# A change to a kernel

A Trainium2 kernel in raw Bass. Each change is traced through the code before it is run; then its result is given, and at the end why.

## The inputs

From the reference program:

~~~python
D_MODEL = 1024
BATCH = 1
SEQ = 256
DEPTH = 1
LRU_WIDTH = 512
LRU_BLOCKS = 8
LRU_BD = LRU_WIDTH // LRU_BLOCKS
LRU_C = 8.0
CONV_W = 4
DIFF_HEADS = 4
DIFF_HD = 64
DIFF_QBLK = 128
SWA_HEADS = 8
SWA_KV_HEADS = 2
SWA_GROUP = SWA_HEADS // SWA_KV_HEADS
SWA_HD = 64
WINDOW = 128
SWA_BLK = WINDOW
N_BRANCHES = 3
BRANCH_WIDTH = 512
REL_BUCKETS = 32
REL_MAX_DIST = 128
N_ATTN_HEADS = DIFF_HEADS + SWA_HEADS
N_EXPERTS = 32
TOP_K = 4
D_FF = 1024
SWIGLU_LIMIT = 7.0
SWIGLU_ALPHA = 1.702
MOE_BLK = 128
NORM_EPS = 1e-6
NEG_INF = -1e30
IN_SPLITS = (LRU_WIDTH, LRU_WIDTH,
             DIFF_HEADS * 2 * DIFF_HD, DIFF_HEADS * 2 * DIFF_HD, DIFF_HEADS * 2 * DIFF_HD,
             SWA_HEADS * SWA_HD, SWA_KV_HEADS * SWA_HD, SWA_KV_HEADS * SWA_HD,
             N_BRANCHES * D_MODEL)
IN_WIDTH = sum(IN_SPLITS)
MEM_LEN = 256
SSM_WIDTH = 512
SSM_GROUP = 16
SSM_GROUPS = SSM_WIDTH // SSM_GROUP
SSM_STATE = 64
DSA_HEADS = 8
DSA_HEAD_DIM = 64
IDX_HEADS = 4
IDX_DIM = 64
def setup_inputs(seed=0):
    out = dict(first_inputs(seed))
    for name, value in second_inputs(seed + 1).items():
        if name != "x":
            out[name + "_2"] = value
    return out
def setup_inputs(seed=0):
    import zlib
    import numpy as np
    out = dict(_drawn_inputs(seed))
    spreads = {}
    factors = {'norm_mix': 3.009,
     'lru_ba': 8.0,
     'lru_bx': 8.0,
     'diff_qnorm': 3.5,
     'diff_knorm': 8.0,
     'diff_subln': 3.221,
     'swa_qnorm': 6.079,
     'swa_knorm': 4.982,
     'swa_sinks': 5.72,
     'b1': 4.225,
     'b2': 5.015,
     'g_mem_2': 8.0,
     'lam_re_2': 200.0,
     'c_re_2': 175.616,
     'g_q_2': 30.292,
     'g_k_2': 28.281,
     'g_qm_2': 8.0,
     'g_km_2': 8.0,
     'b_expert_2': 34.092,
     'lam_im_2': 64.0,
     'log_dt_2': 64.0,
     'b_re_2': 64.0,
     'b_im_2': 64.0,
     'c_im_2': 64.0,
     'w_glu_2': 4.536,
     'g_ffn_2': 6.79,
     'b_group_2': 8.0}
    for name, (base, spread) in spreads.items():
        noise = np.random.default_rng([zlib.crc32(name.encode()), seed]).standard_normal(out[name].shape)
        drawn = base * np.exp(spread * noise) if base else spread * noise
        out[name] = jnp.asarray(drawn.astype(out[name].dtype))
    for name, factor in factors.items():
        out[name] = (out[name] * factor).astype(out[name].dtype)
    return out
~~~

## The kernel

This version passes the check below. Parts that the changes do not touch are left out, as marked.

~~~python
import math
from contextlib import ExitStack
import numpy as np
import concourse.bass as bass
from concourse import mybir
ALU = mybir.AluOpType
ACT = mybir.ActivationFunctionType
F32 = mybir.dt.float32
I32 = mybir.dt.int32
AX = mybir.AxisListType.X
NSLOT = 10
RING = 8
# ... lines 13 to 47 left out
    def wait_ge(self, sem, value):
        if self.met.get(id(sem), 0) < value:
            self.e.wait_ge(sem, value)
            self.met[id(sem)] = value
# ... lines 52 to 59 left out
    def mark(self):
        return (self.sem, self.n)
def bc(ap, axis, shape):
    return ap.unsqueeze(axis).to_broadcast(shape)
# ... lines 64 to 74 left out
def build(nc, a, out, ctx):
    sem = lambda name: ctx.enter_context(nc.semaphore(name))
    s_pe, s_act, s_dve, s_pool = (sem(n) for n in ("s_pe", "s_act", "s_dve", "s_pool"))
    s_w = [sem(f"s_w{i}") for i in range(NSLOT)]
    s_x, s_c, s_c2, s_cv, s_vr, s_b, s_gb, s_g, s_wa = (
        sem(n) for n in ("s_x", "s_c", "s_c2", "s_cv", "s_vr", "s_b", "s_gb", "s_g", "s_wa"))
# ... lines 81 to 88 left out
    small = ctx.enter_context(nc.sbuf_tensor("small", [128, 108], F32))
    psum = ctx.enter_context(nc.psum_tensor("ps", [128, 4096], F32))
    banks = [psum[:, 512 * i:512 * i + 512] for i in range(8)]
    gd = nc.dram_tensor("bias_rows", (12, 384), F32).ap()
    pe, act, dve, pool, got, wts, slot, bank = (Marks(0) for _ in range(8))
    read = Marks((s_pe, 0))
    px, py, psp, pr = Marks(0), Marks(0), Marks(0), Marks(0)
    tables = (pe, act, dve, pool, got, wts, slot, bank, read, px, py, psp, pr)
    def A(off, *shape, part=None):
        n = int(np.prod(shape))
        return cut(ar[:, off:off + n] if part is None else ar[part[0]:part[1], off:off + n], shape)
    def RG_(i, off, *shape):
        n = int(np.prod(shape))
        if i >= RING:
            return A(MORE[i - RING] + off, *shape)
        return cut(ring[:, i * SLOT + off:i * SLOT + off + n], shape)
    def ps(*name):
        return banks[bank[name if len(name) > 1 else name[0]]]
# ... lines 107 to 109 left out
    X, XN, HT, Y, GMo, GFo, KMTo, VMo, CST, VCo, COL = (
        10832, 12880, 14928, 16976, 19024, 20048, 21072, 22096, 23120, 23760, 23888)
    MORE = (GMo, 6736)
    XV, XNV, YV = A(X, 2, 1024), A(XN, 2, 1024), A(Y, 2, 1024)
    HV = A(HT, 8, 256)
    GM, GF = A(GMo, 1024), A(GFo, 1024)
    KMT, VM = A(KMTo, 4, 256), A(VMo, 2, 512)
    ident, j8, ones, iota, upper = (A(CST + 128 * i, 128) for i in range(5))
    VC = A(VCo, 128)
# ... lines 119 to 126 left out
    b_router, sinks, nsink, mod = cols(32), cols(8), cols(8), cols(2, 16)
    A1, A2, cc, sp, spt, halfb = cols(8), cols(8), cols(8), cols(4), cols(4), cols(8)
    lam, g8, ssx, rx = cols(4), cols(1), cols(2), cols(2)
    ssm_, rm = cols(2), cols(2)
    POS = cols(2)
    cg = cols(16)
    craw, gmem = cg[:, 0:8], cg[:, 8:16]
    st_ = [small[:, 16 * i:16 * i + 16] for i in range(2)]
    nrm = small[:, 32:92]
# ... lines 136 to 138 left out
    vecs = [("b_ada0", r8(a["b_ada"][0, 0:2048]), 16),
# ... lines 140 to 143 left out
            ("lam", r8(a["lru_lambda"][0]), 4), ("g_mix", r8(a["g_mix_2"][0]), 8),
            ("g_ffn", r8(a["g_ffn_2"][0]), 8),
            ("d_skip", r8(a["d_skip_2"][0]), 4), ("subln", r8(a["diff_subln"][0]), 1),
            ("g_qm", r8(a["g_qm_2"][0]), 1), ("g_km", r8(a["g_km_2"][0]), 1),
# ... lines 148 to 152 left out
    NROW = row_at[0]
    vcol = lambda name, i=0, n=1: VC[:, rows[name] + i:rows[name] + i + n]
    VR = A(0, 128)
    OH, MK, GS, REL = A(128, 384, part=(0, 32)), A(512, 384, part=(0, 12)), A(896, 384, part=(0, 12)), A(
        1280, 12, part=(0, 32))
    LAMV, LJ = A(1296, 4, 64), A(1552, 2, 64)
# ... lines 159 to 165 left out
    B2, CT = A(HT, 1024, part=(32, 64)), A(HT + 1024, 256, part=(32, 64))
    MRG = [A(GMo + 128 * i, 128) for i in range(2)]
    DQ, DK, DV, SQ = (RG_(4, 1024 * i, 2, 512) for i in range(4))
# ... lines 169 to 181 stand in the diff
    HGR, ATB = A(2048, 8, 64), A(2560, 8, 128)
    ACB, YG_ = A(3584, 4, 256), A(4608, 4, 512)
    SB = A(6656, 1024).rearrange("p (e i b s) -> p e i b s", e=4, i=2, b=2)
# ... lines 185 to 208 left out
    LB = [RG_(3, 512 * i, 4, 128) for i in range(2)]
    LC = [RG_(3, 1024 + 512 * i, 4, 128) for i in range(2)]
    BD = [RG_(3, 2048 + 512 * i, 16, 2, 16) for i in range(2)]
    CR, CI = RG_(3, 3072, 4, 128), RG_(3, 3584, 4, 128)
    U, RT, QM = RG_(6, 0, 4, 256), RG_(6, 1024, 2, 896), RG_(6, 2816, 2, 512)
    S5S = ((ring, 3 * SLOT + 2048, 6 * SLOT + 1024), (ar, XN, Y))
    W5 = [[cut(m[:, o:o + 1024], (4, 256)) for o in (o0, o0 + 1024, o1, o1 + 1024)] for m, o0, o1 in S5S]
    YG, SGT = W5[0][2], W5[0][3]
    TC = RG_(6, 3072, 4, 256)
# ... lines 218 to 228 left out
    w_in, w_in2 = kpn(a["w_in"][0]), kpn(a["w_in_2"][0])
    w_ada = kpn(a["w_ada"][0])
# ... lines 231 to 236 stand in the diff
        held, turn, count = [None] * NSLOT, {}, [0] * NSLOT
        def fetch(name, src, *shape, lane):
            k = turn.get(lane, 0)
            turn[lane] = k + 1
            i = lane[k % len(lane)]
            if held[i] is not None:
                q.wait_ge(done, pe[("free",) + held[i]])
                if held[i][0] in ("w1", "w2"):
                    q.wait_ge(s_px, px[("free",) + held[i]])
                    q.wait_ge(s_py, py[("free",) + held[i]])
            q.e.dma_start(RG_(i, 0, *shape), src).then_inc(sems[i], 16)
            count[i] += 16
            held[i] = tag + name
            slot[tag + name], wts[tag + name] = i, count[i]
        def rest(name, src, *shape):
            q.e.dma_start(RG_(held.index(tag + name), SLOT // 2, *shape), src).then_inc(s_rest, 16)
        return fetch, rest
    def sync(q):
        fetch, rest = fetcher(q, s_w, s_pe)
        d1 = (0, 1, 2, 3)
        def ada(p, h):
            fetch(("ada", p, h), w_ada[:, :, 1024 * p + 512 * h:1024 * p + 512 * h + 512], 8, 512, lane=d1)
        def gate(c):
            fetch(("gate", 1, c), w_in[:, :, 3328 + 512 * c:3840 + 512 * c], 8, 512, lane=d1)
# ... lines 261 to 269 stand in the diff
        for name, c0, n in (("xr", 0, 512), ("gr", 512, 512), ("dq", 1024, 512), ("dk", 1536, 512),
                            ("dv", 2048, 512), ("sq", 2560, 512), ("skv", 3072, 256)):
            fetch((name,), w_in[:, :, c0:c0 + n], 8, n, lane=d1)
# ... lines 273 to 281 left out
        ada(4, 1)
        for h in range(2):
            fetch(("wo", 1, h), kpn(a["w_out"][0])[:, :, HALF(h)], 8, 512, lane=d1)
        ada(5, 0)
        ada(5, 1)
        m1 = (7, 4, 5, 6, 0, 1, 2, 3)
        q.wait_ge(s_pe, pe["br", 1, 1, 1])
        q.wait_ge(s_dve, dve["od"])
        for u in range(NE):
            w1, w2 = a["w1"][0, u], a["w2"][0, u]
            for c in range(4):
                fetch(("w1", u, c), w1[256 * c:256 * c + 256, :].rearrange("(p r) n -> p r n", r=2), 2, 2048,
                      lane=m1)
# ... lines 295 to 300 stand in the diff
            fetch((name,), w_in2[:, :, c0:c0 + n], 8, n, lane=d2)
        q.wait_ge(s_dve, dve["x2", 1])
# ... lines 303 to 306 left out
        got["lam"] = 48
        q.e.dma_start(BR, a["b_re_2"][0].rearrange("(j q) p h -> (q p) j h", q=2)).then_inc(s_bb, 16)
        q.e.dma_start(BI, a["b_im_2"][0].rearrange("(j q) p h -> (q p) j h", q=2)).then_inc(s_bb, 16)
        fetch(("u",), w_in2[:, :, 0:512], 8, 512, lane=d2)
# ... lines 311 to 319 left out
        got["bc"] = k
        def up(n, h, lane):
            w = (a["w_up_ssm_2"], a["w_up_dsa_2"], a["w_up_mem_2"])[n][0]
            fetch(("up", n, h), kpn(w)[:, :, HALF(h)], 4, 512, lane=lane)
        def out2(h, lane):
            fetch(("wo", 2, h), kpn(a["w_out_2"][0])[:, :, HALF(h)], 8, 512, lane=lane)
        for c in range(6):
            fetch(("gate", 2, c), w_in2[:, :, 1988 + 512 * c:2500 + 512 * c], 8, 512, lane=d2)
# ... lines 328 to 361 left out
        for h, tb in ((0, 0), (0, 1), (1, 0), (1, 1)):
            q.wait_ge(s_dve, dve["sum", 2, NE // 4 - 1, 0, tb, h])
            q.e.dma_start(out[0, 128 * tb:128 * tb + 128, HALF(h)], XV[:, tb, HALF(h)]).then_inc(s_out, 16)
        q.wait_ge(s_out, 64)
    class Tensor:
        def __init__(self, t, sems, tag=()):
            self.t, self.sems, self.tag, self.held, self.turn = t, sems, tag, {}, {}
        def claim(self, *name, lane=ALL):
            name = name if len(name) > 1 else name[0]
            k = self.turn.get(lane, 0)
            self.turn[lane] = k + 1
            i = lane[k % len(lane)]
            if i in self.held:
                self.t.wait_ge(*read[self.held[i]])
            self.held[i] = name
            bank[name] = i
            return banks[i]
        def weights(self, *name):
            name = self.tag + name
            self.t.wait_ge(self.sems[slot[name]], wts[name])
            return slot[name]
        def free(self, *name):
            pe[("free",) + self.tag + name] = self.t.n
        def sums(self, o, pairs):
            for i, (l, r) in enumerate(pairs):
                ins = self.t.e.matmul(o, l, r, start=(i == 0), stop=(i == len(pairs) - 1))
            return self.t(ins)
# ... lines 389 to 402 left out
    def tensor_ada(t, w, p, h, lane=ALL):
        W = RG_(w.weights("ada", p, h), 0, 8, 512)
# ... lines 405 to 411 left out
        w.free("ada", p, h)
    def tensor_ada_out(t, w, p, h, lane=ALL):
        b = w.claim("mod", p, h, lane=lane)
        t.wait_ge(s_dve, dve["mr", p, h])
        if p in (2, 5):
            for j in range(4):
                ins = t.e.matmul(b[:, TB(j)], ident[:, 32 * j:32 * j + 1].to_broadcast([128, 128]),
                                 (MR if p == 2 else MRG)[h], start=True, stop=True)
            pe["mod", p, h] = t(ins)
        else:
            pe["mod", p, h] = t(t.e.transpose(b[:, 0:128], MR[h], ident))
    def tensor_start(t, w):
        e = t.e
        t.wait_ge(s_c, 16)
# ... lines 426 to 455 stand in the diff
        for k in ks:
            b = w.claim(name, k)
            for tb in range(2):
                ins = t.e.transpose(b[:, TB(tb)], (XNV if src is None else src)[:, tb, TB(k)], ident)
            pe[name, k] = t(ins)
    def tensor_turned(t, w, name, tb, src):
        t.wait_ge(s_dve, dve["scaled", name, tb])
        for g in range(2):
            b = w.claim(name, tb, g)
            for i in range(4):
                ins = t.e.transpose(b[:, TB(i)], src[:, tb, TB(4 * g + i)], ident)
            pe[name, tb, g] = t(ins)
    def proj_f(t, w, name):
        W = RG_(w.weights(name), 0, 8, 512)
        for f in range(4):
            b = w.claim(name, f)
            pe[name, f] = w.sums(b[:, 0:256], [(W[:, k, TB(f)], HV[:, k, :]) for k in range(8)])
        w.free(name)
    def proj_r(t, w, name, n, after=None):
        W = RG_(w.weights(name), 0, 8, n)
        for tb in range(2):
# ... lines 477 to 479 left out
            pe[name, tb] = w.sums(b[:, 0:n], [(HV[:, k, TB(tb)], W[:, k, :]) for k in range(8)])
        w.free(name)
    def gate_half(t, w, blk, i):
        c, tb, half = i // 4, i // 2 % 2, i % 2
        if half == 0:
            w.claim("gate", blk, c, tb, lane=FILL)
        W = RG_(w.weights("gate", blk, c), 0, 8, 512)
# ... lines 487 to 489 left out
        if half == 1:
            pe["gate", blk, c, tb] = t(ins)
            if tb == 1:
                w.free("gate", blk, c)
    def turned(t, w, name, src, n):
        for c in range(n):
            b = w.claim(name, c, lane=REST)
            for tb in range(2):
                ins = t.e.transpose(b[:, TB(tb)], src[:, tb, TB(c)], ident)
            pe[name, c] = t(ins)
    def turn_p(t, w, blk, u, maps, kc):
        t.wait_ge(s_dve, dve["p", blk, u])
        b = w.claim("pt", blk, u, lane=(6,))
        for n, (i, c) in enumerate([(i, c) for i in maps for c in range(kc)]):
            ins = t.e.transpose(b[:, TB(n)], P[u % 2][:, i, TB(c)], ident)
        pe["pt", blk, u] = t(ins)
    def tensor_dense1(t, w):
        e = t.e
        t.wait_ge(s_dve, dve["xn"])
        tensor_features(t, w, "h1", ks=range(4))
        tensor_ada_out(t, w, 1, 1)
# ... lines 511 to 522 stand in the diff
        t.wait_ge(s_wa, got["wa"])
        for c in range(4):
            t.wait_ge(s_dve, dve["xc", c])
            for i, W in enumerate((WA, WX)):
                b = w.claim("lru", c, i)
                pe["lru", c, i] = w.sums(b[:, 0:256], [(W[:, c, :], XC[:, c, :])])
        proj_r(t, w, "dv", 512)
        proj_r(t, w, "sq", 512)
# ... lines 531 to 596 left out
    def tensor_out(t, w, blk):
# ... lines 598 to 602 left out
        t.wait_ge(s_act, act["mt", blk])
        W = [RG_(w.weights("wo", blk, h), 0, 8, 512) for h in range(2)]
        for tb in range(2):
# ... lines 606 to 614 left out
    TL1, TL2, HL, YL = (4, 5, 6), (3, 4, 5), (0, 1, 2), (6, 7)
# ... lines 616 to 641 left out
    def tensor_route(t, w, m, W, n, cap):
        b = w.claim("rt", m)
        t.wait_ge((s_rt, s_r2)[m - 1], got["rt", m])
# ... lines 645 to 670 left out
    def turned_picks(t, b, u, passes):
        for i, n in enumerate(passes):
            for tb in range(2):
                ins = t.e.transpose(b[:, TB(2 * i + tb)], SWB[:, n, tb, :, :].rearrange("p d s -> p (d s)"), ident)
        return ins
    def gather_pair(t, w, b, p, h, ks):
        e = 2 * p % 4
        for k in ks:
            n = w.sums(b[:, TB(k)], [(XNV[:, tb, TB(4 * h + k)], SB[:, e:e + 2, 0, tb, :]) for tb in range(2)])
        return n
    def gather_weights(t, w, u, lane):
        b = w.claim("swt", 2, u, lane=lane)
        t.wait_ge(s_dve, dve["sel", 2, u])
        for tb in range(2):
            ins = t.e.transpose(b[:, TB(tb)], SWB2[:, 0, tb, :], ident)
        pe["swt", 2, u] = t(ins)
    def gather_rows(t, w, u, lane):
        t.wait_ge(s_dve, dve["pick", 2, u])
        t.wait_ge(s_act, act["rows", 2])
        for h in range(2):
            b = w.claim("hg", 2, u, h, lane=lane)
            for k in range(4):
                pe["hg", 2, u, h, k] = w.sums(b[:, TB(k)], [(XNV[:, tb, TB(4 * h + k)], SB2[u % 2][:, tb, :])
# ... lines 694 to 697 left out
    def spread(t, w, u, lane):
        t.wait_ge(s_act, act["yg", 2, u, 0])
        for tb in range(2):
# ... lines 701 to 706 stand in the diff
        t.wait_ge(s_dve, dve["pick", 1, 1])
        t.wait_ge(s_act, act["rows", 1])
# ... lines 709 to 759 left out
        for u in range(NE):
# ... lines 761 to 876 left out
            px["l2", u] = x.n
            py["l2", u] = y.n
# ... lines 879 to 884 stand in the diff
        for tb in range(2):
            tensor_turned(t, w, "h3", tb, XNV)
        t.wait_ge(s_ssm, got["lam"])
        b = w.claim("lr")
        e.transpose(b[:, 0:16], lr, ident[0:16, 0:16])
        pe["lr"] = t(e.transpose(b[:, 16:32], li, ident[0:16, 0:16]))
        proj_r(t, w, "kqi", 452, "h3")
        proj_r(t, w, "q2", 512)
        def index(tb):
            for pr in range(2):
                for i in range(2):
                    r = slice(64 * i, 64 * i + 64)
                    b = w.claim("ix", tb, pr, i, lane=REST)
                    pe["ix", tb, pr, i] = w.sums(b[:, 0:256], [(QIT[r, pr, TB(tb)], KIT[r, :])])
# ... lines 899 to 913 left out
        for i in range(2):
# ... lines 915 to 920 left out
            t.wait_ge(s_bc, got["bc"])
# ... lines 922 to 1006 left out
        W = RG_(w.weights("glu"), 0, 4, 512)
# ... lines 1008 to 1092 left out
    def sync_past1(q):
        p_pe, p_act, p_dve, p_w = past_sems[0]
        with Region(q, 1, None) as r:
            r.e.dma_start(B1P, a["b1"][0]).then_inc(s_pb, 16)
            fetch, _ = fetcher(r, p_w, p_pe, ("past1",))
# ... lines 1098 to 1102 left out
    def sync_past2(q):
        p_pe, p_act, p_dve, p_w = past_sems[1]
        with Region(q, 2, None) as r:
            fetch, _ = fetcher(r, p_w, p_pe, ("past2",))
# ... lines 1107 to 1246 left out
    def mean_root(v, ss, width, name):
        dve["ms", name] = v(v.own.tensor_scalar(ss, ss, 1.0 / width, 1e-6, ALU.mult, ALU.add))
        v.wait_ge(s_act, act["root", name])
    def scaled_rows(v, dst, src, r):
        for tb in range(2):
            n = v(v.own.tensor_scalar(dst[:, tb, :], src[:, tb, :], r[:, tb:tb + 1], None, ALU.mult))
        return n
    def scaled_block(v, name, tb, dst, src):
        ss, r = ssx[:, tb:tb + 1], rx[:, tb:tb + 1]
        v.wait_ge(s_act, act["sq", name, tb])
# ... lines 1257 to 1273 left out
    def features(v, name, dst, A_, B_):
        for k in range(8):
            v.wait_ge(s_pe, pe[name, k])
            b = ps(name, k)[:, 0:256]
            if B_ is None:
                n = v(v.own.tensor_scalar(dst[:, k, :], b, A_[:, k:k + 1], None, ALU.mult))
            else:
                n = v(v.own.tensor_scalar(dst[:, k, :], b, A_[:, k:k + 1], B_[:, k:k + 1], ALU.mult, ALU.add))
            read[name, k] = v.mark()
        dve[name] = n
    def turned_v(v, name, dst, n, gain, after=None):
        for c in range(n):
            v.wait_ge(s_pe, pe[name, c] if after is None else after)
            k = v(v.own.tensor_scalar(dst[:, c, :], ps(name, c)[:, 0:256], gain, None, ALU.mult))
            read[name, c] = v.mark()
        return k
# ... lines 1290 to 1293 left out
    def vector_ada_out(v, p, h):
        v.wait_ge(s_pe, pe["mod", p, h])
        b = ps("mod", p, h)
        if p in (2, 5):
            v.wait_ge(s_gb, 32)
            g = (GM if p == 2 else GF)[:, HALF(h)]
            v(v.own.tensor_tensor(g, b[:, :], g, ALU.add))
        else:
            c = (p % 3) * 8 + 4 * h
            v(v.own.tensor_tensor(mod[:, p // 3, c:c + 4], b[:, 0:128:32],
                                  vcol("b_ada0" if p < 3 else "b_ada3", c, 4), ALU.add))
        read["mod", p, h] = v.mark()
    def vector_scale(v, A_, nm, p):
        v(v.own.scalar_tensor_tensor(out=A_, in0=mod[:, p, 8:16], scalar=1.0, in1=vcol(nm, 0, 8),
                                     op0=ALU.add, op1=ALU.mult))
    def vector_start(v):
        v.wait_ge(s_pe, pe["cg"])
        dve["cg"] = v(v.own.tensor_copy(cg, ps("cg")[:, 0:16]))
        read["cg"] = v.mark()
        v.wait_ge(s_act, act["c"])
# ... lines 1314 to 1350 stand in the diff
        vector_scale(v, A1, "norm_mix", 0)
    def vector_constants(v):
        v(v.own.tensor_scalar(halfb, vcol("ba", 0, 8), 0.5, None, ALU.mult))
        dve["halfb"] = v.n
        v.wait_ge(s_act, act["spt"])
        v(v.own.tensor_scalar(sp, vcol("lam", 0, 4), -1.0, 0.0, ALU.mult, ALU.max))
        v(v.own.tensor_tensor(sp, sp, spt, ALU.add))
        v(v.own.tensor_scalar(sp, sp, -4.0, None, ALU.mult))
        v(v.own.tensor_tensor(lam[:, 2:3], lam[:, 0:1], lam[:, 1:2], ALU.subtract))
        v(v.own.tensor_scalar(lam[:, 3:4], lam[:, 2:3], -1.0, -LAMBDA_INIT, ALU.mult, ALU.add))
        v(v.own.tensor_scalar(g8, vcol("subln"), 1.0 - LAMBDA_INIT, None, ALU.mult))
    def vector_softmax(v, blk, u, nk, scale, sink):
        st = st_[u % 2]
        v.wait_ge(s_pe, pe["s", blk, u])
        if blk == 1:
            n = u % 4
            bias = (bc(R[:, n, 0:nk][:, ::-1], 1, [128, 2, nk]) if u < 8 else
# ... lines 1368 to 1372 left out
            v(v.own.scalar_tensor_tensor(out=biased, in0=pair(1, u)[:, :, 0:nk], scalar=scale, in1=bias,
# ... lines 1374 to 1376 left out
            v(v.own.tensor_reduce(st[:, 0:2], biased, AX, ALU.max))
            scale = 1.0
        else:
            v(v.own.tensor_reduce(st[:, 0:2], pair(blk, u)[:, :, 0:nk], AX, ALU.max))
        if sink is None:
            dve["nb", blk, u] = v(v.own.tensor_scalar(st[:, 2:4], st[:, 0:2], -scale, None, ALU.mult))
        else:
            v(v.own.scalar_tensor_tensor(out=st[:, 2:4], in0=st[:, 0:2], scalar=-scale, in1=nsink[:, sink:sink + 2],
                                         op0=ALU.mult, op1=ALU.min))
            dve["nb", blk, u] = v(v.own.tensor_tensor(st[:, 8:10], sinks[:, sink:sink + 2], st[:, 2:4], ALU.add))
    def vector_weights(v, blk, u, nk, sink):
# ... lines 1388 to 1391 left out
        v(v.own.reciprocal(st[:, 6:8], st[:, 4:6]))
        for i in range(2):
            n = v(v.own.tensor_scalar(p[:, i, 0:nk], p[:, i, 0:nk], st[:, 6 + i:7 + i], None, ALU.mult))
# ... lines 1395 to 1402 stand in the diff
            v(v.own.tensor_scalar(x, XR[:, c, :], vcol("conv_w", 12 + c), vcol("conv_b", c), ALU.mult, ALU.add))
            for tap in range(3):
                d = 3 - tap
                dve_n = v(v.own.scalar_tensor_tensor(out=x[:, d:256], in0=XR[:, c, 0:256 - d],
                                                     scalar=vcol("conv_w", tap * 4 + c), in1=x[:, d:256],
# ... lines 1408 to 1410 left out
        v(v.own.scalar_tensor_tensor(out=XR, in0=XR, scalar=1.0, in1=bc(sp, 2, [128, 4, 256]),
                                     op0=ALU.add, op1=ALU.mult))
        dve["rg"] = v.n
        v(v.own.scalar_tensor_tensor(out=XC, in0=IG, scalar=1.0, in1=XC, op0=ALU.add, op1=ALU.mult))
        v.wait_ge(s_act, act["aa"])
        v(v.own.tensor_tensor(IG, AA, AA, ALU.mult))
        dve["mult"] = v(v.own.scalar_tensor_tensor(out=XR, in0=IG, scalar=1.0, in1=XR, op0=ALU.add, op1=ALU.mult))
        junk = A(Y, 32, 64)
        v.wait_ge(s_act, act["dk"])
        v(v.own.tensor_tensor(junk, DQK, DQK, ALU.mult))
        v(v.own.tensor_reduce(nrm[:, 0:32], junk, AX, ALU.add))
# ... lines 1422 to 1425 left out
        v(v.own.tensor_reduce(nrm[:, 32:48], junk[:, 0:16, :], AX, ALU.add))
        v(v.own.tensor_tensor(junk[:, 0:4, :], sk3, sk3, ALU.mult))
        v(v.own.tensor_reduce(nrm[:, 48:52], junk[:, 0:4, :], AX, ALU.add))
# ... lines 1429 to 1486 left out
        o3, j3 = (z.rearrange("p b (h w) -> p (b h) w", w=128) for z in (OTK, RG_(5, 2048, 2, 512)))
# ... lines 1488 to 1500 left out
        for tb in range(2):
# ... lines 1502 to 1531 left out
        v(v.own.scalar_tensor_tensor(out=RK, in0=rk, scalar=1.0, in1=SEL[m - 1], op0=ALU.add, op1=ALU.mult))
# ... lines 1533 to 1581 left out
    def vector_spread(v, u):
        order = [(tb, h) for tb in range(2) for h in range(2)]
        if u == NE // 4 - 1:
            order = [(tb, h) for h in range(2) for tb in range(2)]
        for tb, h in order:
            v.wait_ge(s_pe, pe["sp", 2, u, 0, tb, h])
            o = XV[:, tb, HALF(h)]
            dve["sum", 2, u, 0, tb, h] = v(v.own.tensor_tensor(o, ps("sp", 2, u, 0, tb, h)[:, :], o, ALU.add))
            read["sp", 2, u, 0, tb, h] = v.mark()
    def vector_quarters(v, u):
        v.wait_ge(s_pe, pe["sp", 1, u])
        v.wait_ge(s_ps, psp[u])
        for tb in range(2):
            for h in range(2):
                o, b = YV[:, tb, HALF(h)], ps("sp", 1, u, 2 * tb + h)[:, :]
                if u == 0:
                    v(v.own.tensor_copy(o, b))
# ... lines 1599 to 1604 stand in the diff
        v(v.own.memset(E, LOW))
        v.wait_ge(s_pe, pe["rt", 1, 1])
        v.wait_ge(s_b, got["b"])
        b = ps("rt", 1)[:, 0:128].rearrange("p (b n) -> p b n", b=2)[:, :, 0:32]
        v(v.own.tensor_tensor(E[:, :, 0:32], b, bc(b_router, 1, [128, 2, 32]), ALU.add))
        read["rt", 1] = v.mark()
        for tb in range(2):
# ... lines 1612 to 1614 left out
        for tb in range(2):
# ... lines 1616 to 1619 left out
        v(v.own.tensor_reduce(SM, CMB, AX, ALU.add))
        v(v.own.reciprocal(SM, SM))
        dve["cmb", 1] = v(v.own.tensor_tensor(CMB, CMB, bc(SM, 2, [128, 2, 32]), ALU.mult))
# ... lines 1623 to 1636 left out
        for u in range(NE):
# ... lines 1638 to 1644 left out
            for n in range(4):
# ... lines 1646 to 1661 left out
                    v.wait_ge(s_py, py["at", u - 1, 3])
                o = ACB[:, n, :].rearrange("p (r q) -> p q r", r=2)
                dve["ac", u, n] = v(v.own.tensor_tensor(o, lin.rearrange("p (q r) -> p q r", r=2),
# ... lines 1665 to 1670 stand in the diff
        v(v.own.tensor_scalar(k, k, MAGIC, None, ALU.add))
        v(v.own.tensor_scalar(k, k, MAGIC, None, ALU.subtract))
        for cst in (C1, C2, C3):
            v(v.own.scalar_tensor_tensor(out=ang, in0=k, scalar=-cst, in1=ang, op0=ALU.mult, op1=ALU.add))
        return v(v.own.tensor_scalar(ang, ang, 3.1415925, -3.1415925, ALU.min, ALU.max))
    def vector_dense2(v):
        for tb in range(2):
            v(v.own.tensor_tensor(YV[:, tb, :], YV[:, tb, :], GF, ALU.mult))
            dve["x2", tb] = v(v.own.tensor_tensor(XV[:, tb, :], XV[:, tb, :], YV[:, tb, :], ALU.add))
        for tb in range(2):
            scaled_block(v, "h3", tb, XNV, XV)
        for tb in range(2):
            features_block(v, "h3", tb, vcol("g_mix", 0, 8), None)
# ... lines 1684 to 1697 left out
        v.wait_ge(s_pos, got["pos"])
        v(v.own.tensor_copy(PR, PRI.bitcast(I32)))
        own = KD
        v(v.own.tensor_tensor(own, PR.rearrange("p (b q) -> p b q", b=2), bc(ident, 1, [128, 2, 128]), ALU.mult))
        v(v.own.tensor_reduce(POS, own, AX, ALU.add))
        for tb in range(2):
# ... lines 1704 to 1735 left out
        def rotate(h0, n):
            lo, hi = r4[:, :, h0:h0 + n, 0:32], r4[:, :, h0:h0 + n, 32:64]
            w1, w2 = (NJ[:, 896 * i:896 * i + 64 * n].rearrange("p (b h w) -> p b h w", b=2, w=32) for i in range(2))
            cs, sn = (bc(z, 2, [128, 2, n, 32]) for z in (CS, SN))
            v(v.own.tensor_tensor(w1, lo, sn, ALU.mult))
            v(v.own.tensor_tensor(w2, hi, sn, ALU.mult))
            v(v.own.tensor_tensor(lo, lo, cs, ALU.mult))
            v(v.own.tensor_tensor(lo, lo, w2, ALU.subtract))
            v(v.own.tensor_tensor(hi, hi, cs, ALU.mult))
            v(v.own.tensor_tensor(hi, hi, w1, ALU.add))
# ... lines 1746 to 1755 left out
        ss = nrm[:, 16:34]
# ... lines 1757 to 1798 left out
        def turn_in(c):
            m, o0, o1 = S5S[c % 2]
            step = (o1 - o0) // 256
# ... lines 1802 to 1877 left out
        for tb in range(2):
# ... lines 1879 to 1886 left out
    def vector_moe2(v):
# ... lines 1888 to 1891 left out
        v.wait_ge(s_r2, got["rt", 2])
# ... lines 1893 to 1896 left out
        for tb in range(2):
# ... lines 1898 to 1900 left out
        for tb in range(2):
# ... lines 1902 to 1908 left out
        for tb in range(2):
# ... lines 1910 to 1914 left out
        for tb in range(2):
# ... lines 1916 to 1951 left out
    def root(s, ss, name):
        s.wait_ge(s_dve, dve["ms", name])
        act["root", name] = s(s.own.activation(ss, ss, ACT.Sqrt))
    def root_block(s, name, tb, ready, junk):
        s.wait_ge(s_dve, ready)
        act["sq", name, tb] = s(s.own.activation(junk[:, tb, :], XV[:, tb, :], ACT.Square,
                                                 accum_out=ssx[:, tb:tb + 1]))
        root(s, ssx[:, tb:tb + 1], (name, tb))
    def squares(s, name, src, junk, ss):
        for tb in range(2):
            n = s(s.own.activation(junk[:, tb, :], src[:, tb, :], ACT.Square, accum_out=ss[:, tb:tb + 1]))
        act["sq", name] = n
    def scalar_start(s):
        e = s.e
        e.dma_start(CGR[0:8, :], r8(a["c"][0])).then_inc(s_cv, 16)
# ... lines 1967 to 1978 stand in the diff
            for o in range(0, 128, width):
# ... lines 1980 to 1985 stand in the diff
        few = [(REL, a["rel_bias"]), (OH, a["consts"][0:32, 384:768]), (MK, a["consts"][0:12, 768:1152]),
               (b_router, a["b_router"][0:1, :].partition_broadcast(128)),
               (LAMV, a["diff_lambda"][0:1].partition_broadcast(128)),
               (sinks, a["swa_sinks"][0:1, :].partition_broadcast(128))]
        for dst, src in few:
            e.dma_start(dst, src).then_inc(s_b, 16)
        got["b"] = 16 * len(few)
        s.wait_ge(s_pool, pool["wax"])
        k = 0
        for W, nm in ((WA, "lru_wa"), (WX, "lru_wx")):
            for hf in range(2):
                r = slice(64 * hf, 64 * hf + 64)
# ... lines 1998 to 2011 stand in the diff
        s.wait_ge(s_dve, dve["lam"])
        s(s.own.activation(lam[:, 0:2], lam[:, 0:2], ACT.Exp))
        act["spt"] = s(s.own.activation(spt, spt, ACT.Ln, bias=1.0))
        e.dma_start(gd, GS).then_inc(s_g, 16)
# ... lines 2016 to 2018 left out
        got["rt", 1] = 16
# ... lines 2020 to 2022 left out
    def scalar_rows(s, name, dst, n=512):
        for tb in range(2):
            s.wait_ge(s_pe, pe[name, tb])
            k = s(s.own.activation(dst[:, tb, :], ps(name, tb)[:, 0:n], ACT.Copy))
            read[name, tb] = s.mark()
        act[name] = k
    def scalar_gate(s, blk, g):
        c, tb = g // 2, g % 2
        s.wait_ge(s_pe, pe["gate", blk, c, tb])
        n = s(s.own.activation(GATE[c][:, tb, :], ps("gate", blk, c, tb)[:, :], ACT.Tanh, scale=0.5))
# ... lines 2033 to 2035 left out
    def scalar_exps(s, blk, u, nk, scale, sink):
# ... lines 2037 to 2054 left out
    def scalar_mt(s, blk):
        for k in range(8):
            s.wait_ge(s_pe, pe[f"mt{blk}", k])
# ... lines 2058 to 2060 left out
    def scalar_dense1(s):
        for name, dst in (("xr", XR), ("gr", GRT)):
# ... lines 2063 to 2081 left out
        for tb in range(2):
# ... lines 2083 to 2104 left out
        for tb in range(2):
            root_block(s, "h2", tb, dve["x1", tb, 1], YV)
        k = 16
        for dst, src in ((GQ, a["g_q_2"][0:1, :].partition_broadcast(128)),
                         (GK, a["g_k_2"][0:1, :].partition_broadcast(128)), (INV, a["consts"][:, 1408:1440])):
            s.e.dma_start(dst, src).then_inc(s_pos, 16)
# ... lines 2111 to 2143 left out
    def scalar_gather_pair(s, p, h):
# ... lines 2145 to 2148 left out
        act["hg", 1, p, h] = s(s.own.activation(HGB[p % 2][:, 4 * h:4 * h + 4, :],
                                                ps("hg", 1, p, h).rearrange("p (k s) -> p k s", k=4), ACT.Copy))
        read["hg", 1, p, h] = s.mark()
    def scalar_rest(s, u):
# ... lines 2153 to 2156 left out
        act["rest", u] = s(s.own.activation(HGR, ps("hr", u).rearrange("p (k s) -> p k s", k=8), ACT.Copy))
        read["hr", u] = s.mark()
    def scalar_gather_weights(s, u):
# ... lines 2160 to 2162 left out
        s(s.own.activation(SWT2[u % 2][:, 0:1, :], ps("swt", 2, u)[:, 0:256].rearrange("p (i q) -> p i q", i=1),
                           ACT.Copy))
        read["swt", 2, u] = s.mark()
    def scalar_gather(s, u, l1):
        scalar_gather_weights(s, u)
        for h in range(2):
            s.wait_ge(s_pe, pe["hg", 2, u, h, 3])
            if u > 1:
                s.wait_ge(s_pe, l1(u - 2))
            n = s(s.own.activation(HGB[u % 2][:, 4 * h:4 * h + 4, :],
# ... lines 2173 to 2178 stand in the diff
        for tb in range(2):
            n = s(s.own.activation(CMB[:, tb, :], E[:, tb, 0:32], ACT.Exp, bias=NM[:, tb:tb + 1]))
        act["cmb", 1] = n
# ... lines 2182 to 2187 left out
        def sigmoid(u, n):
            glu, _, sg = TM[n % 2]
            s.wait_ge(s_dve, dve["glu", u, n])
            act["sg", u, n] = s(s.own.activation(sg, glu, ACT.Sigmoid, scale=1.702))
        def evict(u, n):
# ... lines 2193 to 2199 left out
            act["yg", 1, u, n] = s(s.own.activation(YG_[:, n, :], ps("l2", u, n)[:, :], ACT.Copy))
            read["l2", u, n] = s.mark()
        for u in range(NE):
# ... lines 2203 to 2220 left out
            evict(u, 1)
            turned_act(s, u, 3, (3,))
# ... lines 2223 to 2228 stand in the diff
            s.wait_ge(s_pe, pe["at", u, k])
        elif k == 2:
# ... lines 2231 to 2237 left out
        for i, n in enumerate(passes):
            o = ATB.rearrange("p (s r) n -> p r s n", s=4)[:, :, :, 32 * n:32 * n + 32]
            m = s(s.own.activation(o, ps("at", u, k)[:, 256 * i:256 * i + 256].rearrange(
                "p (r s n) -> p r s n", r=2, s=4), ACT.Copy))
        read["at", u, k] = s.mark()
        act["at", u, k] = m
    def scalar_dense2(s):
        e = s.e
        for tb in range(2):
# ... lines 2247 to 2259 left out
        for tb in range(2):
# ... lines 2261 to 2268 left out
        def turn(name, dst, n):
            for c in range(n):
                s.wait_ge(s_pe, pe[name, c])
                o = dst if n == 1 else dst[:, c, :]
                k = s(s.own.activation(o, ps(name, c)[:, 0:256], ACT.Copy))
                read[name, c] = s.mark()
            return k
# ... lines 2276 to 2352 left out
        for tb in range(2):
# ... lines 2354 to 2356 left out
        for tb in range(2):
# ... lines 2358 to 2361 left out
        for tb in range(2):
# ... lines 2363 to 2390 left out
    def gpsimd(g):
# ... lines 2392 to 2400 left out
        while n < 256:
# ... lines 2402 to 2408 left out
            step = min(16, 512 // n)
# ... lines 2410 to 2482 left out
~~~

## The check

Each version is built for the chip and then run in the instruction-level simulator with its race detector on. The run must end, and the outputs must be finite and agree with the reference within bounds. A version can fail by a data race, a semaphore race, a deadlock, NaN or inf, wrong values, a read of memory that it has not written, or a refusal by the build. The simulator fills memory that was never written with NaN and refuses most reads of bytes that still belong to an earlier tile.

## Change 1, to the kernel above

~~~diff
--- before.py
+++ after.py
@@ -169,13 +169,15 @@
     DQK = RG_(4, 0, 32, 64)
     SQT, SK2, KT2, OTK = RG_(4, 0, 4, 256), RG_(4, 1024, 2, 256), RG_(4, 1536, 2, 256), RG_(4, 3072, 2, 512)
     XR, XC, IG, AA = (RG_(5, 1024 * i, 4, 256) for i in range(4))
-    KM, KMJ = RG_(5, 2048, 2, 512), RG_(5, 3072, 2, 512)
     R, GRT = RG_(6, 0, 12, 256), RG_(6, 3072, 4, 256)
     QT, KT = A(XN, 4, 256), A(XN + 1024, 4, 256)
     P = [A(Y + 512 * i, 2, 256) for i in range(2)]
     PT = [A(Y + 1024 + 512 * i, 4, 128) for i in range(2)]
     MG, MT = A(Y, 2, 1024), A(XN, 8, 256)
-    MEMT = A(Y, 8, 256)
+    memory_rows = lambda: RG_(slot["mem",], 0, 2, 1024)
+    memory_junk = lambda: RG_(slot["mem",], 2048, 2, 1024)
+    memory_features = lambda: RG_(slot["mem",], 2048, 8, 256)
+    memory_keys = lambda: [RG_(slot["mem",], 1024 * i, 2, 512) for i in range(2)]
     OTMP = [A(2048 + 512 * i, 512) for i in range(2)]
     XS = A(0, 2, 1024)
     HGB = [A(1024 * i, 8, 128) for i in range(2)]
@@ -231,6 +233,7 @@
     wkv = kpn(a["w_mem_kv_2"][0])
     LATE = {1: (2, 1), 5: (3, 0), 9: (3, 1)}
     LATE_BIAS = 14
+    MEMORY = 21
     HALF = lambda h: slice(512 * h, 512 * h + 512)
     TB = lambda tb: slice(128 * tb, 128 * tb + 128)
     def fetcher(q, sems, done, tag=()):
@@ -261,9 +264,6 @@
         def branch(n):
             for h in range(2):
                 fetch(("br", n, h), kpn(a["w_branch"][0, n])[:, :, HALF(h)], 4, 512, lane=d1)
-        fetch(("mem",), a["mem_2"][0].rearrange("(b p) d -> p b d", p=128), 2, 1024, lane=d1)
-        for h in range(2):
-            fetch(("kv", h), wkv[:, :, HALF(h)], 8, 512, lane=d1)
         for p in range(2):
             for h in range(2):
                 ada(p, h)
@@ -295,6 +295,11 @@
             for g in range(2):
                 fetch(("w2", u, g), w2[512 * g:512 * g + 512, :].rearrange("(s p r) n -> p s r n", s=2, r=2),
                       2, 2, 1024, lane=m1)
+            if u == MEMORY:
+                fetch(("mem",), a["mem_2"][0].rearrange("(b p) d -> p b d", p=128), 2, 1024, lane=m1)
+            if u in (MEMORY + 2, MEMORY + 3):
+                h = u - MEMORY - 2
+                fetch(("kv", h), wkv[:, :, HALF(h)], 8, 512, lane=m1)
         sync_past1(q)
         d2 = (0, 1, 2)
         for name, c0, n in (("kqi", 1024, 452), ("q2", 512, 512), ("qm", 1476, 512)):
@@ -426,30 +431,13 @@
         t.wait_ge(s_cv, 32)
         b = w.claim("cg")
         pe["cg"] = t(e.transpose(b[:, 0:16], CGR, ident[0:16, 0:16]))
-        MX = RG_(w.weights("mem"), 0, 2, 1024)
-        t.wait_ge(s_dve, dve["mn"])
-        for k in range(8):
-            b = w.claim("mt", k)
-            for tb in range(2):
-                ins = e.transpose(b[:, TB(tb)], MX[:, tb, TB(k)], ident)
-            pe["mt", k] = t(ins)
-        w.free("mem")
-        t.wait_ge(s_dve, dve["mt"])
-        for h in range(2):
-            W = RG_(w.weights("kv", h), 0, 8, 512)
-            for tb in range(2):
-                b = w.claim("kv", h, tb)
-                pe["kv", h, tb] = w.sums(b[:, :], [(MEMT[:, k, TB(tb)], W[:, k, :]) for k in range(8)])
-            w.free("kv", h)
-        t.wait_ge(s_vr, got["vr"])
-        b = w.claim("vc")
-        pe["vc"] = t(e.transpose(b[:, 0:NROW], VR[0:NROW, :], ident[0:NROW, 0:NROW]))
-        t.wait_ge(s_b, got["b"])
-        b = w.claim("gs")
-        pe["gs"] = w.sums(b[0:12, 0:384], [(REL, OH)])
         chunks = [(p, h) for p in range(2) for h in range(2)]
         for n, (p, h) in enumerate(chunks):
             tensor_ada(t, w, p, h)
+            if n == 0:
+                t.wait_ge(s_vr, got["vr"])
+                b = w.claim("vc")
+                pe["vc"] = t(e.transpose(b[:, 0:NROW], VR[0:NROW, :], ident[0:NROW, 0:NROW]))
             if n:
                 tensor_ada_out(t, w, *chunks[n - 1])
     def tensor_features(t, w, name, src=None, ks=range(8)):
@@ -511,12 +499,9 @@
         tensor_features(t, w, "h1", ks=range(4, 8))
         t.wait_ge(s_dve, dve["h1"])
         proj_f(t, w, "xr")
-        t.wait_ge(s_dve, dve["km"])
-        for c in range(4):
-            b = w.claim("kmt", c)
-            for tb in range(2):
-                ins = e.transpose(b[:, TB(tb)], KM[:, tb, TB(c)], ident)
-            pe["kmt", c] = t(ins)
+        t.wait_ge(s_b, got["b"])
+        b = w.claim("gs")
+        pe["gs"] = w.sums(b[0:12, 0:384], [(REL, OH)])
         proj_f(t, w, "gr")
         proj_r(t, w, "dq", 512)
         proj_r(t, w, "dk", 512)
@@ -701,6 +686,30 @@
             for h in range(2):
                 b = w.claim("sp", 2, u, 0, tb, h, lane=lane)
                 pe["sp", 2, u, 0, tb, h] = w.sums(b[:, :], [(SWT2[u % 2][:, 0, TB(tb)], YG2[:, HALF(h)])])
+    def tensor_memory(t, w, step):
+        if step == 1:
+            t.wait_ge(s_dve, dve["mn"])
+            for k in range(8):
+                b = w.claim("mt", k, lane=TL1)
+                for tb in range(2):
+                    ins = t.e.transpose(b[:, TB(tb)], memory_rows()[:, tb, TB(k)], ident)
+                pe["mt", k] = t(ins)
+        if step in (2, 3):
+            h = step - 2
+            t.wait_ge(s_dve, dve["mt"])
+            W = RG_(w.weights("kv", h), 0, 8, 512)
+            for tb in range(2):
+                b = w.claim("kv", h, tb, lane=TL1)
+                pe["kv", h, tb] = w.sums(b[:, :], [(memory_features()[:, k, TB(tb)], W[:, k, :]) for k in range(8)])
+            w.free("kv", h)
+        if step == 4:
+            t.wait_ge(s_dve, dve["km"])
+            for c in range(4):
+                b = w.claim("kmt", c, lane=TL1)
+                for tb in range(2):
+                    ins = t.e.transpose(b[:, TB(tb)], memory_keys()[0][:, tb, TB(c)], ident)
+                pe["kmt", c] = t(ins)
+            w.free("mem")
     def tensor_moe1(t, w):
         e = t.e
         tensor_route(t, w, 1, WR1, 32, 128)
@@ -879,6 +888,7 @@
             for g in range(2):
                 w.free("w2", u, g)
                 px["free", "w2", u, g], py["free", "w2", u, g] = x.n, y.n
+            tensor_memory(t, w, u - MEMORY)
         spread1(NE - 1, counts[NE - 1])
     def tensor_dense2(t, w):
         e = t.e
@@ -1314,37 +1324,17 @@
         v(v.own.scalar_tensor_tensor(out=cc, in0=cc, scalar=1.0, in1=craw, op0=ALU.add, op1=ALU.mult))
         v(v.own.tensor_scalar(cc, cc, 0.5, None, ALU.mult))
         dve["cb"] = v(v.own.tensor_copy(CB, bc(cc, 2, [128, 8, 32])))
-        MX = RG_(slot["mem",], 0, 2, 1024)
-        v.wait_ge(s_act, act["sq", "mem"])
-        mean_root(v, ssm_, 1024.0, "mem")
-        v(v.own.reciprocal(rm, ssm_))
-        dve["mn"] = scaled_rows(v, MX, MX, rm)
-        features(v, "mt", MEMT, gmem, None)
         v.wait_ge(s_act, act["sq", "x"])
         mean_root(v, ssx, 1024.0, "x")
         v(v.own.reciprocal(rx, ssx))
         dve["xn"] = scaled_rows(v, XNV, XV, rx)
-        v.wait_ge(s_act, act["kv"])
-        k3, j3 = (z.rearrange("p b (h w) -> p (b h) w", w=128) for z in (KM, KMJ))
-        ss = nrm[:, 0:8]
-        v(v.own.tensor_tensor(j3, k3, k3, ALU.mult))
-        v(v.own.tensor_reduce(ss, j3, AX, ALU.add))
-        mean_root(v, ss, 128.0, "km")
-        v(v.own.reciprocal(ss, ss))
-        dve["km"] = v(v.own.tensor_tensor(k3, k3, bc(ss, 2, [128, 8, 128]), ALU.mult))
-        v.wait_ge(s_pe, pe["vc"])
-        dve["vc"] = v(v.own.tensor_copy(VC[:, 0:NROW], ps("vc")[:, 0:NROW]))
-        read["vc"] = v.mark()
-        v.wait_ge(s_b, got["b"])
-        v.wait_ge(s_pe, pe["gs"])
-        dve["gs"] = v(v.own.tensor_tensor(GS, ps("gs")[0:12, 0:384], MK, ALU.add))
-        read["gs"] = v.mark()
-        v(v.own.tensor_scalar(nsink, sinks, -1.0, None, ALU.mult))
-        v(v.own.tensor_tensor(LJ, LAMV[:, 0:4:2, :], LAMV[:, 1:4:2, :], ALU.mult))
-        dve["lam"] = v(v.own.tensor_reduce(lam[:, 0:2], LJ, AX, ALU.add))
         chunks = [(p, h) for p in range(2) for h in range(2)]
         for n, (p, h) in enumerate(chunks):
             vector_ada(v, p, h)
+            if n == 0:
+                v.wait_ge(s_pe, pe["vc"])
+                dve["vc"] = v(v.own.tensor_copy(VC[:, 0:NROW], ps("vc")[:, 0:NROW]))
+                read["vc"] = v.mark()
             if n:
                 vector_ada_out(v, *chunks[n - 1])
         vector_ada_out(v, *chunks[-1])
@@ -1395,8 +1385,14 @@
         dve["p", blk, u] = n
     def vector_dense1(v):
         features(v, "h1", HV, A1, mod[:, 0, 0:8])
+        v.wait_ge(s_b, got["b"])
+        v.wait_ge(s_pe, pe["gs"])
+        dve["gs"] = v(v.own.tensor_tensor(GS, ps("gs")[0:12, 0:384], MK, ALU.add))
+        read["gs"] = v.mark()
+        v(v.own.tensor_scalar(nsink, sinks, -1.0, None, ALU.mult))
+        v(v.own.tensor_tensor(LJ, LAMV[:, 0:4:2, :], LAMV[:, 1:4:2, :], ALU.mult))
+        dve["lam"] = v(v.own.tensor_reduce(lam[:, 0:2], LJ, AX, ALU.add))
         vector_constants(v)
-        turned_v(v, "kmt", KMT, 4, vcol("g_km"))
         for c in range(4):
             v.wait_ge(s_act, act["xr", c])
             x = XC[:, c, :]
@@ -1599,6 +1595,25 @@
                 else:
                     v(v.own.tensor_tensor(o, b, o, ALU.add))
                 read["sp", 1, u, 2 * tb + h] = v.mark()
+    def vector_memory(v, step):
+        if step == 0:
+            v.wait_ge(s_act, act["sq", "mem"])
+            mean_root(v, ssm_, 1024.0, "mem")
+            v(v.own.reciprocal(rm, ssm_))
+            dve["mn"] = scaled_rows(v, memory_rows(), memory_rows(), rm)
+        if step == 1:
+            features(v, "mt", memory_features(), gmem, None)
+        if step == 2:
+            v.wait_ge(s_act, act["kv"])
+            k3, j3 = (z.rearrange("p b (h w) -> p (b h) w", w=128) for z in memory_keys())
+            ss = nrm[:, 0:8]
+            v(v.own.tensor_tensor(j3, k3, k3, ALU.mult))
+            v(v.own.tensor_reduce(ss, j3, AX, ALU.add))
+            mean_root(v, ss, 128.0, "km")
+            v(v.own.reciprocal(ss, ss))
+            dve["km"] = v(v.own.tensor_tensor(k3, k3, bc(ss, 2, [128, 8, 128]), ALU.mult))
+        if step == 4:
+            turned_v(v, "kmt", KMT, 4, vcol("g_km"))
     def vector_moe1(v):
         features_block(v, "h2", 1, A2, mod[:, 1, 0:8])
         vector_ada(v, 5, 0)
@@ -1665,6 +1680,7 @@
                                                         sg.rearrange("p (q r) -> p q r", r=2), ALU.mult))
                 if n == 0 and u == LATE_BIAS:
                     biases()
+            vector_memory(v, u - MEMORY)
         vector_quarters(v, NE - 1)
     def vector_angles(v, ang, k):
         v(v.own.tensor_scalar(k, ang, 1.0 / TWO_PI, None, ALU.mult))
@@ -1967,12 +1983,6 @@
         e.dma_start(CGR[8:16, :], r8(a["g_mem_2"][0])).then_inc(s_cv, 16)
         e.dma_start(A(CST, 384), a["consts"][:, 0:384]).then_inc(s_c, 16)
         e.dma_start(XV, a["x"][0].rearrange("(b p) d -> p b d", p=128)).then_inc(s_x, 16)
-        s.wait_ge(s_dve, dve["cg"])
-        act["c"] = s(s.own.activation(cc, craw, ACT.Tanh, scale=0.5))
-        MX = RG_(slot["mem",], 0, 2, 1024)
-        s.wait_ge(s_w[slot["mem",]], wts["mem",])
-        squares(s, "mem", MX, YV, ssm_)
-        root(s, ssm_, "mem")
         k = 0
         for name, src, n in vecs:
             width = 64 if name in ("dqn", "dkn", "sqn", "skn") else 128
@@ -1980,6 +1990,8 @@
                 e.dma_start(VR[rows[name]:rows[name] + n, o:o + width], src).then_inc(s_vr, 16)
                 k += 16
         got["vr"] = k
+        s.wait_ge(s_dve, dve["cg"])
+        act["c"] = s(s.own.activation(cc, craw, ACT.Tanh, scale=0.5))
         s.wait_ge(s_x, 16)
         squares(s, "x", XV, XNV, ssx)
         root(s, ssx, "x")
@@ -1998,14 +2010,6 @@
                 e.dma_start(W[r, :, r], a[nm][0].rearrange("(c h) i j -> h i c j", h=2)[hf]).then_inc(s_wa, 16)
                 k += 16
         got["wa"] = k
-        for h, dst in ((0, KM), (1, VM)):
-            for tb in range(2):
-                s.wait_ge(s_pe, pe["kv", h, tb])
-                n = s(s.own.activation(dst[:, tb, :], ps("kv", h, tb)[:, :], ACT.Copy))
-                read["kv", h, tb] = s.mark()
-            if h == 0:
-                act["kv"] = n
-                root(s, nrm[:, 0:8], "km")
         s.wait_ge(s_dve, dve["vc"])
         s(s.own.activation(spt, vcol("lam", 0, 4), ACT.Abs))
         s(s.own.activation(spt, spt, ACT.Exp, scale=-1.0))
@@ -2173,6 +2177,20 @@
                                    ps("hg", 2, u, h)[:, :].rearrange("p (k s) -> p k s", k=4), ACT.Copy))
             read["hg", 2, u, h] = s.mark()
         act["hg", 2, u] = n
+    def scalar_memory(s, step):
+        if step == 0:
+            s.wait_ge(s_w[slot["mem",]], wts["mem",])
+            squares(s, "mem", memory_rows(), memory_junk(), ssm_)
+            root(s, ssm_, "mem")
+        if step in (2, 3):
+            h = step - 2
+            for tb in range(2):
+                s.wait_ge(s_pe, pe["kv", h, tb])
+                n = s(s.own.activation((memory_keys()[0], VM)[h][:, tb, :], ps("kv", h, tb)[:, :], ACT.Copy))
+                read["kv", h, tb] = s.mark()
+            if h == 0:
+                act["kv"] = n
+                root(s, nrm[:, 0:8], "km")
     def scalar_moe1(s):
         scalar_rows1(s, 0)
         s.wait_ge(s_dve, dve["nm", 1])
@@ -2223,6 +2241,7 @@
             scalar_turned(s, u, 3)
             for n in (2, 3):
                 evict(u, n)
+            scalar_memory(s, u - MEMORY)
         s.e.dma_start(PRI.bitcast(I32), a["positions_2"][0:1, :].partition_broadcast(128)).then_inc(s_pos, 16)
     def turned_act(s, u, k, passes):
         if k < 2:
~~~

### Trace

1. Hunks in order.
   - Views: `KM`, `KMJ` and `MEMT` go. Four lambdas place memory rows, junk, features and keys in the ring slot `slot["mem",]`.
   - Constant: `MEMORY = 21`.
   - `sync`, start: the fetches of `mem`, `kv 0` and `kv 1` on lane `d1` go.
   - `sync`, expert loop: `mem` is fetched on lane `m1` after expert 21's weights, and `kv` after those of 23 and 24.
   - `tensor_start`: transposes of `mem`, the kv products and `gs` go; `vc` moves after the first ada chunk.
   - `tensor_dense1`: the `kmt` transposes go; `gs` arrives after `xr`.
   - `tensor_memory`: new, steps 1 to 4, banks from `TL1` = (4, 5, 6); called at the end of each expert trip.
   - `vector_start`, `vector_dense1`: memory work leaves; `vc`, `gs`, `nsink` and `lam` move.
   - `vector_memory`, `scalar_memory`: new, called at the end of the trips.
   - `scalar_start`: memory squares and kv evictions go; `act["c"]` moves after the vector loads.

2. View sizes. `fetch` for an (8, 512) weight takes 4096 floats, and `rest` uses `SLOT // 2` as the upper half, so a slot holds at least 4096. Rows take 0..2047, and junk and features take 2048..4095. Keys and key junk take 0..1023 and 1024..2047, over the rows. All stay inside a slot, and the total space does not grow.

3. First `sync` hunk, question: does removing three `d1` fetches disturb the slots? `lane[k % len(lane)]` shifts every later `d1` fetch by three positions. Each consumer uses `slot[name]` through `w.weights`, and each reuse waits on `pe[("free",) + held[i]]`. The shift is carried by name for ring weights.

4. Expert-loop fetches, the counter run by hand. Each expert makes four `w1` fetches and two `w2` fetches on `m1 = (7, 4, 5, 6, 0, 1, 2, 3)`, eight positions.
   - u = 0: k = 0..5, slots 7, 4, 5, 6, 0, 1.
   - u = 1: k = 6..11; k = 8 comes back to slot 7 and waits for expert 0's `w1` c 0.
   - u = 21: k = 126..131.
   - `mem`: k = 132, 132 mod 8 = 4, so slot 0. It waits for the holder from k = 124, which is u = 20 (120..125), `w2` g 0. Expert 20 frees that without memory work.
   - u = 22: k = 133..138, slots 1, 2, 3, 7, 4, 5.
   - u = 23: `w1` c 0 is k = 139, slot 6. `w1` c 1 is k = 140, 140 mod 8 = 4: slot 0 again.

5. What does k = 140 wait for? After k = 132, `held[i] = tag + name` leaves `held[0] = ("mem",)`. The fetch of `("w1", 23, 1)` therefore executes `q.wait_ge(done, pe[("free",) + held[i]])` with the key `("free", "mem")`. The inner `if held[i][0] in ("w1", "w2")` does not apply.

6. Who writes that mark? `w.free("mem")` stands only in `tensor_memory`, under `if step == 4:`. The call is `tensor_memory(t, w, u - MEMORY)`, so step 4 is the end of trip u = 25. `free` records `self.t.n`, the tensor count after the `kmt` transposes. The old `w.free("mem")` directly after the `mt` transposes has been removed.

7. Can tensor reach the end of trip 25 without `w1` of expert 23, chunk 1? Trip u ends with `w.free("w2", u, g)` and `px["free", "w2", u, g], py[...] = x.n, y.n`, so expert u's weights have been used by then. The loop's middle is left out, but even with work pulled forward, expert 23 must be computed before trip 23's `w2` frees, and its chunk 1 must be in SBUF first. The weight wait is `self.t.wait_ge(self.sems[slot[name]], wts[name])`.

8. The cycle is then: sync stops at k = 140 for a tensor count of trip 25; tensor stops in trip 23 for the DMA of k = 140, which has not been issued. Sync is one program in order, so `kv 0` (after expert 23's fetches), `kv 1` and the weights of 24 and 25 stand behind it too. Step 2's `w.weights("kv", 0)` is a second dependency on the same stalled queue. Scalar and vector then wait on tensor.

9. Question: could `slot` or the lane differ, so that the reuse comes later? `turn` is keyed by the lane tuple and both fetches pass `lane=m1`; eight distinct entries give a return after exactly eight fetches. From `mem` there are six in u = 22 and two in u = 23, with no other fetch between. To hold the slot through trip 25 would need 1 + 6·3 + 2 = 21 positions. The two extra slots (`NSLOT = 10`) are not in `m1`. The wait stands.

10. Earlier failures: the moved `gs`. Scalar waits at `s.wait_ge(s_dve, dve["lam"])`, so it cannot yet evict `xr`. Tensor issues `gs` after four `xr` claims. Claims back from `gs` are xr 3, 2, 1, 0 and h1 7, 6, 5, 4, so the eighth, if `ALL` is the eight banks, is h1 4, whose reader is vector's `features`. Vector finishes `features` before it waits for `gs`, so `gs` is not stuck behind scalar. `vector_constants` then waits for `act["spt"]`, which needs only `lam` and `vc`, both already marked.

11. `vc` moved: tensor waits `s_vr` for `got["vr"]`. Scalar now issues those loads before its wait on `dve["cg"]`, so they depend on nothing later. The first use, `vector_ada_out` of chunk 0, follows the `vc` copy in vector order, one trip later.

12. Memory step 0 at u = 21: scalar waits `s_w[slot["mem",]]` at `wts["mem",]`, the squares write junk in the upper half, and vector waits `act["sq", "mem"]` before `mean_root`. Vector scales the rows and marks `mn`. At u = 22 tensor waits `mn`, claims banks 4 to 6, and vector's `features` reads and releases each. These run before trip 23 needs k = 140 and close among themselves. `gmem` lies in `cg`, written at the start; its fate in left-out lines is unseen.

13. Keys over rows: `memory_keys()[0]` is written after `pe["kv", 0, tb]`, which follows all `mt` transposes on tensor, whose matmuls the Trainium skill states complete in program order. No overwrite race shows, and the stall precedes this step.

14. Weighing. The moved start-up work closes on its waits. The slot cycle is certain on every schedule: one `mem` hold of four trips in a ring that turns in eight fetches. The forecast is that the simulator finds sync, at the fetch of expert 23's second `w1` chunk, and tensor waiting on each other for ever.

Verdict before the run: it deadlocks (chance of passing: 3 in 100).

### Result

The version deadlocked.

~~~text
DeadlockException: Deadlock detected!
simulate(): machine quiescent with 37 timeline(s) still parked — deadlock:
  Core 0: PE waits for SP, SP waits for PE.
  The program has branches, so an instruction said to be still to come may never run.
  Core 0: PE is stuck at I-11057 (Matmult, kernel.py:787): s_w0 (Sem104) is 416 and must be >= 432. SP I-411 (DMACopy, kernel.py:250) would add 16, but SP is stuck at it; 21 more instructions would add to it.
  Core 0: SP is stuck at I-411 (DMACopy, kernel.py:250): s_pe (Sem100) is 449 and must be >= 490. PE I-11064 (Matmult, kernel.py:787) wou
~~~

## Trying a fix

Steps 5 to 8 found this fault: SP I-411, in `fetch`, is the refetch of slot 0, parked while `s_pe` is 449 of 490; PE I-11057 waits for its increment, `s_w0` 416 to 432. The repair tried here keeps later fetches off memory's slot; the message's end is cut.

~~~diff
--- before.py
+++ after.py
@@ -298,4 +298,6 @@
             if u == MEMORY:
                 fetch(("mem",), a["mem_2"][0].rearrange("(b p) d -> p b d", p=128), 2, 1024, lane=m1)
+                i = m1.index(slot["mem",])
+                m1 = m1[i + 1:] + m1[:i]
             if u in (MEMORY + 2, MEMORY + 3):
                 h = u - MEMORY - 2
~~~

After `mem`, the lane becomes (1, 2, 3, 7, 4, 5, 6), oldest holder first, so no expert or `kv` fetch waits for `("free", "mem")`. With `kv 0` inserted, expert 24's six fetches wait for expert 23's matching slots, which trip 23 frees. No space is added. The risks are left-out code that pulls expert products forward with seven slots, and memory steps 2 to 4, which the stall hid. The printed waits close, so passing is likelier. Chance of passing: 77 in 100.

The patched version passed the check.

The run confirms that rotating `m1` past the `mem` slot closes the wait, and that memory steps 2 to 4 finish; the patched version was not run on a chip. It cures the fault. It gives up slot 0 for the rest of the expert loop, although `w.free("mem")` comes at the end of trip 25. The forecast's remark on pulled-forward products concerned left-out lines. The printed code shows no second place to mend.

## Why change 1 failed

The rule comes from the code: in a ring fetched by one queue in order, a slot's reuse must not wait for work that needs that reuse or a fetch behind it. Before the change, `mem` was fetched first on `d1`, and `w.free("mem")` stood directly after the `mt` transposes, which needed no later fetch. A chip would hang too: the Trainium skill's debugging page names an unsatisfiable set of semaphore waits as a usual cause.

The trace in hindsight. The verdict before the run was right, by the right cause. Steps 4 to 8 decided it. One number in step 9 is false: "1 + 6·3 + 2 = 21 positions". Experts 22 to 25 make four trips of six fetches, so the count is 1 + 6·4 + 2 = 27. The verdict does not rest on it. Step 7 reasoned past a left-out expert loop, and the result settles that PE does need the fetch. Steps 3 and 12 left views over slots 0 to 3 and the fate of `gmem` open; the patched version keeps those lines and passed.

To carry over. When a buffer held across several trips is put in a round-robin weight ring, count the fetches until its slot comes round and check that the work marking it free needs neither that reuse nor any fetch queued behind it.
